# A change to a kernel

A Trainium2 kernel in raw Bass. Each change is traced through the code before it is run; then its result is given, and at the end why.

## The inputs

From the reference program:

~~~python
D_MODEL = 2048
BATCH = 1
SEQ = 256
DEPTH = 1
DEC_BATCH = 8
DEC_SEQ = 8
PAST_LEN = 256
PAGE_SIZE = 128
HEAD_DIM = 128
N_HEADS = D_MODEL // HEAD_DIM
N_ATT_HEADS = N_HEADS // 2
N_GDN_HEADS = N_HEADS - N_ATT_HEADS
W_ATT = N_ATT_HEADS * HEAD_DIM
W_GDN = N_GDN_HEADS * HEAD_DIM
D_IN = 3 * W_ATT + 4 * W_GDN + 2 * N_GDN_HEADS
MOBA_BLOCK = 256
MOBA_TOP_K = 3
Q_CHUNK = 16
GDN_CONV = 4
GDN_CHUNK = 64
D_FF = 256 * ((8 * D_MODEL // 3 + 255) // 256)
FFN_CONV = 3
NUM_BUCKETS = 32
MAX_DISTANCE = 128
EPS = 1e-6
NEG = -1e30
kernel_name = 'hymba_gdn_moba_convffn_step'
_drawn_inputs = setup_inputs
def setup_inputs(seed: int = 0) -> dict:
    key = jax.random.key(seed)
    ks = jax.random.split(key, 24)
    f32 = jnp.float32
    n_pages = PAST_LEN // PAGE_SIZE
    n_pool = (5 * DEC_BATCH * n_pages + 3) // 4
    def nrm(k, shape, s):
        return jax.random.normal(k, shape, f32) * s
    page_table = jax.random.permutation(ks[4], n_pool)[:DEC_BATCH * n_pages].reshape(DEC_BATCH, n_pages).astype(jnp.int32)
    dt = jnp.exp(jax.random.uniform(ks[12], (DEPTH, N_GDN_HEADS), f32, math.log(1e-3), math.log(1e-1)))
    return {
        'x_prompt': nrm(ks[0], (BATCH, SEQ, D_MODEL), 1.0),
        'x_sample': nrm(ks[1], (DEC_BATCH, DEC_SEQ, D_MODEL), 1.0),
        'cache_k': nrm(ks[2], (DEPTH, n_pool, PAGE_SIZE, N_ATT_HEADS, HEAD_DIM), 1.0),
        'cache_v': nrm(ks[3], (DEPTH, n_pool, PAGE_SIZE, N_ATT_HEADS, HEAD_DIM), 1.0),
        'page_table': page_table,
        'state_gdn': nrm(ks[5], (DEPTH, DEC_BATCH, N_GDN_HEADS, HEAD_DIM, HEAD_DIM), 0.1),
        'state_gdn_conv': nrm(ks[6], (DEPTH, DEC_BATCH, GDN_CONV - 1, 3 * W_GDN), 1.0),
        'state_ffn_conv': nrm(ks[7], (DEPTH, DEC_BATCH, FFN_CONV - 1, 2 * D_FF), 1.0),
        'rms_mix_w': 1.0 + nrm(ks[8], (DEPTH, D_MODEL), 0.02),
        'w_in': nrm(ks[9], (DEPTH, D_MODEL, D_IN), D_MODEL ** -0.5),
        'gdn_conv_w': nrm(ks[10], (DEPTH, GDN_CONV, 3 * W_GDN), GDN_CONV ** -0.5),
        'gdn_a_log': jnp.log(jax.random.uniform(ks[11], (DEPTH, N_GDN_HEADS), f32, 1.0, 16.0)),
        'gdn_dt_bias': dt + jnp.log(-jnp.expm1(-dt)),
        'gdn_norm_w': 1.0 + nrm(ks[13], (DEPTH, HEAD_DIM), 0.02),
        'w_out': nrm(ks[14], (DEPTH, D_MODEL, D_MODEL), D_MODEL ** -0.5),
        'rms_ffn_w': 1.0 + nrm(ks[15], (DEPTH, D_MODEL), 0.02),
        'w_up': nrm(ks[16], (DEPTH, D_MODEL, 2 * D_FF), D_MODEL ** -0.5),
        'ffn_conv_w': nrm(ks[17], (DEPTH, FFN_CONV, 2 * D_FF), FFN_CONV ** -0.5),
        'ffn_conv_b': nrm(ks[18], (DEPTH, 2 * D_FF), 0.02),
        'w_down': nrm(ks[19], (DEPTH, D_FF, D_MODEL), D_FF ** -0.5),
        'rel_bias': nrm(ks[20], (NUM_BUCKETS, N_ATT_HEADS), 0.5),
        'final_norm_w': 1.0 + nrm(ks[21], (D_MODEL,), 0.02),
    }
def setup_inputs(seed=0):
    import zlib
    import numpy as np
    out = dict(_drawn_inputs(seed))
    spreads = {}
    factors = {'gdn_norm_w': 6.364, 'rms_ffn_w': 2.745, 'ffn_conv_b': 4.121, 'final_norm_w': 2.765}
    for name, (base, spread) in spreads.items():
        noise = np.random.default_rng([zlib.crc32(name.encode()), seed]).standard_normal(out[name].shape)
        drawn = base * np.exp(spread * noise) if base else spread * noise
        out[name] = jnp.asarray(drawn.astype(out[name].dtype))
    for name, factor in factors.items():
        out[name] = (out[name] * factor).astype(out[name].dtype)
    return out
~~~

## The kernel

This version passes the check below. Parts that the changes do not touch are left out, as marked.

~~~python
import math
import numpy as np
import concourse.bass as bass
from concourse import mybir
F32 = mybir.dt.float32
F32R = mybir.dt.float32r
I32 = mybir.dt.int32
ACT = mybir.ActivationFunctionType
ALU = mybir.AluOpType
AX = mybir.AxisListType
P = 128
DM = 2048
KT = DM // P
SEQ, DB, DT = 256, 8, 8
NS = DB * DT
TOK = SEQ + NS
# ... lines 17 to 21 left out
NBK = 32
NEG = -1e30
EPS = 1e-6
SCALE = P ** -0.5
CQ = 4
CC = 256
RING = 4
BLK = 32
LEVELS = [1, 2, 4, 8, 16]
CONST_COLS = {}
def constants():
    i = np.arange(P)
    c, r = i[None, :], i[:, None]
    parts = {
        "ident": c == r,
        "ones": np.ones((P, P)),
        "upto": r <= c,
        "upto8": (r <= c) & (r // DT == c // DT),
        "same8": r // DT == c // DT,
        "negP": np.where(r <= c, 0.0, NEG),
        "neg8": np.where((r <= c) & (r // DT == c // DT), 0.0, NEG),
        "causal": np.where(c <= r, 0.0, NEG),
        "batch": (r // DT == np.arange(DB)[None, :]),
        "batch4": (r // DT % 4 == np.arange(4)[None, :]),
    }
    own = r % 32 // DT == np.arange(4)[None, :]
    parts["pick"] = np.broadcast_to(np.arange(33)[None, :] == 1, (P, 33))
# ... lines 49 to 54 stand in the diff
    parts["identB"] = cb == rb
    parts["blocks"] = c // BLK == r // BLK
    for s in LEVELS:
        parts[f"lev{s}"] = (rb // (2 * s) == cb // (2 * s)) & (rb // s != cb // s) & (rb < cb)
    m = np.arange(3 * P)
    n = np.maximum(2 * P - 1 - m, 0)
    nf = np.maximum(n, 1).astype(np.float32)
    half = NBK // 2
    large = half + (np.log(nf / np.float32(half)) / np.float32(math.log(128 / half)) * half).astype(np.int32)
    bucket = np.where(n < half, n, np.minimum(large, NBK - 1))
    parts["bucket"] = np.concatenate([bucket[None, :] == np.arange(NBK)[:, None], np.zeros((P - NBK, 3 * P))], 0)
    at = 0
    for k, v in parts.items():
        CONST_COLS[k] = (at, v.shape[1])
        at += v.shape[1]
    return np.concatenate([np.asarray(v, np.float32) for v in parts.values()], 1)
CONSTS = constants()
# ... lines 72 to 111 left out
ROOT_AT = 6
# ... lines 113 to 122 left out
def gdn_steps(g):
# ... lines 124 to 157 left out
    for j in range(2):
        s += [("P", "us", g, j)] + ([("V", "um", g, 1)] if j == 0 else [])
        for h in (2 * j, 2 * j + 1):
            s += (tail[:1] if h == 1 else []) + [("V", "us", g, h), ("G", "so", g, h)]
    if g:
        s += [("P", "gs"), ("A", "gs"), ("G", "gs")]
# ... lines 164 to 166 left out
def att_steps(g):
    s = [("G", "pk", g, 0), ("G", "pk", g, 1)]
    s = s + [("G", "hk", g)] if g else [("G", "hk", g)] + s
    s += [("V", "hk", g), ("P", "hb", g), ("V", "hb", g)]
    for t in range(3):
        s += [("P", "kv", g, t), ("A", "kv", g, t), ("G", "kv", g, t)]
    s += [("G", "pv", g, 2), ("G", "pv", g, 0), ("G", "pv", g, 1), ("G", "pv", g, 3)]
    s += [("P", "S", g, 0), ("V", "S", g, 0), ("A", "E", g, 0)]
    for h in range(4):
        if h < 3:
# ... lines 177 to 201 stand in the diff
def ffn_param_steps():
    s = []
    for r in range(5):
        s += [("P", "fp", r), ("A", "fp", r)]
    return s
# ... lines 207 to 217 stand in the diff
PACE = {"P": 0.85, "A": 1, "V": 1, "G": 1}
SPREAD = {"delta": 1.4, "attention": 1.25}
PARTS = 4
LO_LATER = 8
EARLY_A = ("hk", "hb", "pk", "pv", "kv")
def gdn_first(x, start):
    if x[1] in ("qs", "nr"):
# ... lines 225 to 231 left out
def schedule():
# ... lines 233 to 242 left out
    chain = [(x, ROOT_AT + 1) for x in scalar_steps()]
# ... lines 244 to 256 left out
    at, i = 0, 0
# ... lines 258 to 295 left out
    n, at = {}, {}
# ... lines 297 to 318 left out
def heads(ap, n):
    return ap[:, 0:4 * n].rearrange("p (h n) -> p h n", h=4)
def build(nc, I, O):
# ... lines 322 to 326 left out
        def put(self, name, shape, dt=F32):
            size = 4 * int(np.prod(shape[1:]))
            t = nc.alloc_sbuf_tensor_at(name, shape, dt, offset=self.at)
            self.at += -(-size // 64) * 64
            assert self.at <= top, (name, self.at - top)
            return t
# ... lines 333 to 340 left out
    cst = sp_.put("consts", [P, CONSTS.shape[1]])
    small = sp_.put("small", [P, 704])
# ... lines 343 to 347 left out
    reg = [m.put(f"reg{g}", [P, 12, TOK]) for g in range(2)]
    zz_at = m.at
    zz = m.put("z_gate", [P, 8, TOK])
    work_at = m.at
# ... lines 352 to 370 left out
    S = m.put("state", [P, 4, P])
# ... lines 372 to 389 left out
    ksq = nc.alloc_sbuf_tensor_at("k_squares", [P, 4, TOK], F32, offset=bv_at)
    ssm2 = nc.alloc_sbuf_tensor_at("state_s2", [P, DB, P], F32, offset=xx_at)
    upto_hi = [nc.alloc_sbuf_tensor_at(f"upto_g_hi{i}", [P, 4, P], F32R, offset=o) for i, o in ((0, dec0_at), (1, setat))]
    upto_lo = [nc.alloc_sbuf_tensor_at(f"upto_g_lo{i}", [P, 4, P], F32R, offset=o) for i, o in ((0, kb_at), (1, tk_at))]
    umask = nc.alloc_sbuf_tensor_at("u_mask", [P, 4, P], F32, offset=setat + 4 * 2048)
    w = Span(work_at)
# ... lines 396 to 400 left out
    r0.at = mixer_at + 2 * 4 * DM
# ... lines 402 to 404 left out
    abT = r0.put("ab_t", [P, TOK])
    rsb0 = r0.put("rb_rows", [P, 3 * P])
    a = Span(work_at)
    vt = a.put("v_tok", [P, 3, 4, P])
    kst_at = a.at
    pz = a.put("probs_z", [P, 2, 4 * (P + DT)])
# ... lines 411 to 428 stand in the diff
    fnewT = fm.put("ffn_new_t", [P, 2 * FT, 18])
    hf = fm.put("hid", [P, 2, 2, TOK])
    fue = fm.put("ffn_ext", [P, 2, 2, 338])
    sqb = fm.put("squares", [P, 2, 2, TOK])
    rs2 = fm.put("root", [P, TOK])
    assert fm.at <= zz_at
    frow = nc.alloc_sbuf_tensor_at("ffn_rows", [P, 20, P], F32, offset=zz_at)
    zhi = nc.alloc_sbuf_tensor_at("gated_hi", [P, 8, TOK], F32R, offset=mixer_at + 4 * 4 * TOK)
    zlo = nc.alloc_sbuf_tensor_at("gated_lo", [P, 8, TOK], F32R, offset=zz_at)
    fm = Span(work_at)
# ... lines 439 to 442 left out
    yo = nc.alloc_sbuf_tensor_at("y_rows", [P, 3, DM], F32, offset=yo_at)
# ... lines 444 to 447 left out
    psB = nc.alloc_psum_tensor("ps_small", [P, 4, 512], F32)
    b0, b1, b2, b3 = (psB[:, i, :] for i in range(4))
    def C(name, n=P, m_=None):
        at, width = CONST_COLS[name]
        return cst[0:n, at:at + (width if m_ is None else m_)]
    cols = {}
    at = 0
# ... lines 455 to 463 left out
    def diagonal(ap):
        return ap.rearrange("p (j x) -> p j x", j=4)[:, :, 0:P].rearrange("p j (h t) -> p j h t", h=4)[:, :, :, 0:DT]
# ... lines 466 to 485 left out
    done = {"P": sem("pe_step"), "V": sem("dve_step"), "A": sem("act_step"), "G": sem("pool_step")}
    link_sem = {"V": sem("dve_link"), "A": sem("act_link"), "G": sem("pool_link")}
# ... lines 488 to 492 left out
    rb_out, rb_copied, hk_in, kv_out = sem("rb_out"), sem("rb_copied"), sem("hankel_in"), [sem(f"kv_out{i}") for i in range(2)]
    pk_in = [sem(f"k_pages_in{i}") for i in range(2)]
# ... lines 495 to 500 left out
    fin = {k: sem("fin_" + k) for k in ("sq", "sqs", "ss", "ms", "mt", "mr", "r", "w", "t", "ev", "half", "x7", "y0", "y1", "out", "nt", "ne", "no")}
    links = {"V": 0, "A": 0, "G": 0}
    def link(e, E, ins):
        links[E] += 1
        ins.then_inc(link_sem[E], 1)
        e.wait_ge(link_sem[E], links[E])
    def after(e, *key):
        e.wait_ge(done[key[0]], TALLY[key])
# ... lines 509 to 519 left out
        at = 512 * (q if t < 2 else q % 2)
# ... lines 521 to 561 left out
    with block:
        @block.sync
        def _(sp):
            def load(slot, src, use):
                sp.dma_start(raw[:, slot], src).then_inc(raw_in[slot], 16)
            prompt = I["x_prompt"][0].rearrange("(t p) d -> p t d", p=P)
            sample = I["x_sample"].rearrange("b t d -> (b t) d")
            def x_quarter(q):
                cols_ = slice(512 * q, 512 * q + 512)
                sp.dma_start(xraw[:, 0:2, cols_], prompt[:, :, cols_]).then_inc(x_in[q], 16)
                if q == 0:
                    sp.dma_start(cst[:, 0:P], I["consts"][:, 0:P]).then_inc(ident_in, 16)
                sp.dma_start(xraw[0:NS, 2, cols_], sample[:, cols_]).then_inc(x_in[q], 16)
# ... lines 575 to 582 left out
            sp.dma_start(cst[:, P:], I["consts"][:, P:]).then_inc(consts_in, 16)
# ... lines 584 to 587 left out
            def up_source(i, q):
                pp_, kind, kq = q // 8, (q // 4) % 2, UP_ROWS[q % 4]
                rows = w_up[kq * CQ * P:(kq + 1) * CQ * P, :].rearrange("(k p) n -> p k n", p=P)
# ... lines 591 to 601 left out
            for it in range(NLOOP):
                for t in range(48):
                    half, q = t // 24, t % 24
# ... lines 605 to 623 left out
        def _(act):
            def finish(ins):
                ins.then_inc(done["A"], 1)
            def hi_part(c, slot, use):
                act.wait_ge(raw_in[slot], use * 16 + 16)
                if not isinstance(c, int) or c >= RING:
                    act.wait_ge(mm_done, c - RING + 1)
                act.activation(whi[:, slot], raw[:, slot], ACT.Copy).then_inc(hi_done, 1)
# ... lines 632 to 664 left out
            def step(x):
# ... lines 666 to 743 left out
                elif name == "o":
                    rows = out_rows(k[1])
                    after(act, "P", "os", *k)
                    finish(act.activation(bv[rows].rearrange("p h d -> p (h d)"), b2[rows], ACT.Copy))
                elif name == "oq":
                    rows = out_rows(k[1])
# ... lines 750 to 756 left out
                elif name == "kv":
# ... lines 758 to 764 left out
                    if 3 * g + t >= 2:
                        act.wait_ge(kv_out[t % 2 if g == 0 else (t + 1) % 2], 32 * ((3 * g + t) // 2))
                    if g == 1:
                        act.wait_ge(kv_out[t % 2], 32 * (1 if t == 1 else 2))
                    k_bank, v_bank = (b0, b1) if t == 1 else (b2, b3)
                    act.activation(kst[0:n, (3 * g + t) % 2].rearrange("p h d -> p (h d)"), k_bank[0:n], ACT.Copy)
                    finish(act.activation(vt[0:n, t].rearrange("p h d -> p (h d)"), v_bank[0:n], ACT.Copy))
                elif name == "E":
                    g, h = k
                    after(act, "V", "S", g, h)
                    s_ = sc[:, h % 2]
                    r_ = ast[:, h % 2]
                    act.activation(s_[:, 0:256], s_[:, 0:256], ACT.Exp, bias=r_[:, 0:1], accum_out=r_[:, 2:3])
                    finish(act.activation(s_[:, 256:384], s_[:, 256:384], ACT.Exp, bias=r_[:, 1:2], accum_out=r_[:, 3:4]))
                elif name == "T":
                    g, h = k
                    after(act, "P", "T", g, h)
                    finish(act.activation(pt[:, h % 2], b2[:, 0:384], ACT.Copy))
                elif name == "O":
# ... lines 784 to 792 stand in the diff
                    finish(act.activation(sc[:, q, 0:TOK], sc[:, q, 0:TOK], ACT.Exp, bias=ast[:, q, 0:1], accum_out=ast[:, q, 2:3]))
                elif name == "PT":
# ... lines 795 to 802 stand in the diff
                elif name == "OT":
# ... lines 804 to 814 stand in the diff
                    act.wait_ge(mm_done, FIRST["wg"])
                    after(act, "A", "OT", g, 1)
                    finish(act.activation(xhi[:, 4 * g:4 * g + 4, :], reg[g][:, 0:4, :], ACT.Copy))
                elif name == "fload":
                    act.wait_ge(mm_done, FIRST["wa0"])
                    act.dma_start(frow[0:88, 0:3, :], I["ffn_conv_w"][0].rearrange("m (f c) -> f m c", c=P)).then_inc(fl_in, 16)
                    act.dma_start(frow[0:88, 3, :], I["ffn_conv_b"][0].rearrange("(f c) -> f c", c=P)).then_inc(fl_in, 16)
# ... lines 822 to 824 left out
                elif name == "fp":
                    r = k[0]
                    after(act, "P", "fp", r)
                    finish(act.activation(pF[:, :, 4 * r:4 * r + 4].rearrange("p f j -> p j f"),
                                          psB[:, r % 2, 0:4 * 88].rearrange("p (j f) -> p j f", j=4), ACT.Copy))
# ... lines 830 to 887 left out
            def f_hi(wv, par, pair):
                act.wait_ge(f["h"], wv + 1)
                act.activation(hhi[:, par, 2 * pair:2 * pair + 2, :], hf[:, pair], ACT.Copy).then_inc(f["hhi"], 1)
# ... lines 891 to 902 left out
            for it in range(NLOOP):
                for t in range(48):
                    half, q = t // 24, t % 24
# ... lines 906 to 911 left out
            def new_rows_out(r):
                m_ = min(4, 18 - 4 * r)
                act.wait_ge(fin["nt"], r + 1)
                act.activation(frow[0:88, 4 * r:4 * r + m_, :],
                               psA[0:88, r % 4, 0:m_ * P].rearrange("p (j c) -> p j c", j=m_), ACT.Copy).then_inc(fin["ne"], 1)
# ... lines 917 to 925 left out
            def rows_of_y(q):
                for t in range(3):
                    rows = y_rows(t, q)
                    act.wait_ge(fin["t"], 3 * q + t + 1)
                    act.activation(yo[rows, t, y_cols(t, q)], psA[rows, t, :], ACT.Copy).then_inc(fin["ev"], 1)
# ... lines 931 to 954 left out
            act.activation(yo[:, 1, 0:1024], yo[:, 1, 0:1024], ACT.Copy, scale=root_).then_inc(fin["y1"], 1)
            act.activation(yo[:, 1, 1024:1536], yo[:, 1, 1024:1536], ACT.Copy, scale=root_)
            act.wait_ge(fin["t"], 11)
            act.activation(yo[:, 1, 1536:2048], psA[:, 1, :], ACT.Copy, scale=root_).then_inc(fin["y1"], 1)
        @block.vector
        def _(dve):
            def finish(ins):
                ins.then_inc(done["V"], 1)
            def chain(ins):
                link(dve, "V", ins)
            def tt(out, a_, b_, op):
                return dve.tensor_tensor(out, a_, b_, op)
            def lo_part(c, slot):
                dve.wait_ge(hi_done, c + 1)
                dve.tensor_tensor(wlo[:, slot], raw[:, slot], whi[:, slot].bitcast(F32), ALU.subtract).then_inc(lo_done, 1)
            def evac(n):
                name, p = PAIRS[n]
                bank = 2 * (n % 2)
# ... lines 973 to 980 left out
                if name[0] == "a":
# ... lines 982 to 985 left out
                    tt(reg[g][:, kind * 4 + h:kind * 4 + h + 2, :], two, over_heads(root1, 2), ALU.mult).then_inc(evac_done, 1)
# ... lines 987 to 1012 left out
            def add_pair(m_):
# ... lines 1014 to 1016 left out
                bank = 2 * (n % 2)
                k0 = 2 * out_pair(name, p)
                x = xres[:, k0:k0 + 2, :]
                tt(x, psA[:, bank:bank + 2, 0:TOK], x, ALU.add).then_inc(add_done, 1)
# ... lines 1021 to 1029 left out
            def step(x):
# ... lines 1031 to 1078 left out
                    dve.tensor_copy(sm("ab", P, 0, 32), b1[:, 0:32])
                    chain(dve.tensor_copy(sm("ab", NS, 32, 48), b1[0:NS, 32:48]))
# ... lines 1081 to 1225 left out
                elif name == "oc":
                    g, u = k
                    rows = out_rows(u)
# ... lines 1229 to 1246 left out
                elif name == "o1":
                    u = k[1]
                    rows = out_rows(u)
# ... lines 1250 to 1253 left out
                elif name == "o2":
                    u = k[1]
                    rows = out_rows(u)
# ... lines 1257 to 1273 left out
                elif name == "us":
# ... lines 1275 to 1281 left out
                    bank = h % 2 * 2
# ... lines 1283 to 1287 left out
                elif name == "hb":
# ... lines 1289 to 1297 left out
                    finish(tt(win, win, over_free(C("ownneg"), DT), ALU.add))
                elif name == "S":
                    g, h = k
                    after(dve, "P", "S", g, h)
                    s_ = sc[:, h % 2]
                    b_ = psB[:, h % 2, :]
                    if h == 0:
                        after(dve, "V", "hk", g)
                    dve.scalar_tensor_tensor(out=s_[:, 0:256], in0=b_[:, 0:256], scalar=SCALE, in1=bm[:, h, :],
                                             op0=ALU.mult, op1=ALU.add)
                    chain(dve.scalar_tensor_tensor(out=s_[:, 256:384], in0=b_[:, 256:384], scalar=SCALE,
                                                   in1=bm[:, h, P:2 * P], op0=ALU.mult, op1=ALU.add))
                    dve.tensor_reduce(ast[:, h % 2, 0:1], s_[:, 0:256], AX.X, ALU.max, negate=True)
                    finish(dve.tensor_reduce(ast[:, h % 2, 1:2], s_[:, 256:384], AX.X, ALU.max, negate=True))
                elif name == "N":
                    g, h = k
                    s_ = sc[:, h % 2]
                    after(dve, "A", "E", g, h)
                    r_ = ast[:, h % 2]
                    chain(dve.reciprocal(r_[:, 4:6], r_[:, 2:4]))
# ... lines 1318 to 1339 stand in the diff
                elif name == "SN":
                    q = k[1]
                    after(dve, "A", "SE", *k)
                    chain(dve.reciprocal(ast[:, q, 4:5], ast[:, q, 2:3]))
                    finish(dve.tensor_scalar(sc[:, q, 0:TOK], sc[:, q, 0:TOK], ast[:, q, 4:5], None, ALU.mult))
                elif name == "mg":
                    g = k[0]
                    after(dve, "A", "mg", g)
                    four = slice(4 * g, 4 * g + 4)
                    finish(tt(zlo[:, four, :], zz[:, four, :], zhi[:, four, :].bitcast(F32), ALU.subtract))
                elif name == "ma":
                    g = k[0]
                    after(dve, "A", "ma", g)
                    four = slice(4 * g, 4 * g + 4)
                    finish(tt(xlo[:, four, :], reg[g][:, 0:4, :], xhi[:, four, :].bitcast(F32), ALU.subtract))
# ... lines 1355 to 1387 left out
            def second_mean():
                dve.wait_ge(ssq2, 1)
                dve.tensor_scalar(rs2[:, :], b3[:, 0:TOK], 1.0 / DM, EPS, ALU.mult, ALU.add).then_inc(rms_v, 1)
# ... lines 1391 to 1444 left out
            def f_add(blk, d):
                dve.wait_ge(mm_done, down_start(blk) + d + 1)
                x = xres[:, 2 * d:2 * d + 2, :]
                bank = 2 * (d % 2)
                tt(x, psB[:, bank:bank + 2, 0:TOK], x, ALU.add).then_inc(f["add"], 1)
# ... lines 1450 to 1462 left out
            dve.memset(small[0:1, 0:1], 0.0).then_inc(f["add"], 2)
# ... lines 1464 to 1472 left out
            for it in range(NLOOP):
                for t in range(48):
                    half, q = t // 24, t % 24
# ... lines 1476 to 1505 left out
            for j in range(2):
                if j:
                    dve.wait_ge(mm_done, down_start(NB - 1) + 8)
                else:
                    dve.wait_ge(fin["half"], 1)
                tt(xres[:, 14 + j, :], psB[:, 2 + j, 0:TOK], xres[:, 14 + j, :], ALU.add).then_inc(fin["x7"], 1)
# ... lines 1512 to 1526 left out
            scale(every, 0, slice(0, 1024)).then_inc(fin["y0"], 1)
            scale(every, 0, slice(1024, 1536))
            dve.wait_ge(fin["t"], 10)
            scale(every, 0, slice(1536, 2048), psA[:, 0, :]).then_inc(fin["y0"], 1)
            scale(low, 2, slice(0, 1024)).then_inc(fin["y0"], 1)
            scale(high, 2, slice(0, 512))
            dve.wait_ge(fin["t"], 12)
            scale(high, 2, slice(512, 1024), psA[high, 2, :]).then_inc(fin["y0"], 1)
        @block.tensor
        def _(pe):
            def finish(ins):
                ins.then_inc(done["P"], 1)
# ... lines 1539 to 1555 left out
            def project(c):
# ... lines 1557 to 1573 left out
                bank = 2 * (n % 2)
# ... lines 1575 to 1582 left out
            def turn(out, in_, n):
                return pe.transpose(out, in_, C("ident", n, n))
# ... lines 1585 to 1591 left out
            def step(x):
# ... lines 1593 to 1623 left out
                elif name == "ab":
                    after(pe, "V", "wab")
                    after(pe, "V", "root")
                    for kk_ in range(KT):
                        at = 32 * (kk_ % 4)
                        ins = pe.matmul(b0[at:at + 32, 0:TOK], wabs[:, kk_, :], xres[:, kk_, :], start=kk_ < 4, stop=kk_ >= KT - 4,
                                        skip_group_check=True)
# ... lines 1631 to 1800 left out
                elif name == "ot":
                    n = unit(k[1])[0]
                    rows = out_rows(k[1])
# ... lines 1804 to 1836 left out
                elif name == "gs":
                    pe.wait_ge(new_done, 12)
                    after(pe, "V", "us", 1, 2)
                    rows = gnew[:, :, :].rearrange("p r f -> p (r f)")
# ... lines 1841 to 1863 left out
                elif name == "T":
                    g, h = k
                    after(pe, "V", "N", g, h)
                    if h == 0:
                        after(pe, "A", "kv", g, 2)
                    s_ = sc[:, h % 2]
                    turn(b2[:, 0:P], s_[:, 256:384], P)
                    turn(b2[:, P:2 * P], s_[:, 0:P], P)
                    finish(turn(b2[:, 2 * P:3 * P], s_[:, P:2 * P], P))
                elif name == "O":
                    g, h = k
                    after(pe, "A", "T", g, h)
                    if h:
                        after(pe, "A", "O", g, h - 1)
                    pe.matmul(b3[:, 0:SEQ], vt[:, 0, h, :], pt[:, h % 2, 0:SEQ], start=True, stop=False)
                    finish(pe.matmul(b3[:, P:SEQ], vt[:, 1, h, :], pt[:, h % 2, SEQ:SEQ + P], start=False, stop=True))
                elif name == "hb":
                    g = k[0]
                    after(pe, "V", "hk", g)
                    after(pe, *(("A", "OT", 0, 1) if g else ("V", "oz", 1, 2)))
                    if g == 0:
                        after(pe, "A", "gs")
# ... lines 1886 to 1926 stand in the diff
                    for j in range(4):
                        pe.wait_ge(pv_in[j], 32 * (2 * g + q + 1))
                        for i in range(2):
                            for h in range(4):
                                at = P * j + 32 * h
                                pe.matmul(b3[32 * h:32 * h + 32, 384:512], pz[:, i, at:at + 32], vp[:, j, i, h, :],
                                          start=j == 0 and i == 0, stop=False, skip_group_check=True)
                    for h in range(4):
                        ins = pe.matmul(b3[32 * h:32 * h + 32, 384:512], po[0:NS, 32 * h:32 * h + 32], vt[0:NS, 2, h, :],
                                        start=False, stop=True, skip_group_check=True)
# ... lines 1937 to 1943 stand in the diff
                    if r >= 2:
                        after(pe, "A", "fp", r - 2)
                    for j in range(4):
                        ins = turn(psB[:, r % 2, 88 * j:88 * j + 88], frow[0:88, 4 * r + j, :], 88)
                    finish(ins)
                else:
# ... lines 1950 to 1955 left out
            def up(c, blk, q):
# ... lines 1957 to 1964 left out
                bank = 2 * (pair % 2)
                products(c, q % RING, psA[:, bank:bank + 2, :], UP_ROWS[turn_] * CQ, turn_ == 0, turn_ == 3, xhi, xlo)
            def down(c, blk, d, par, first_tile=None):
# ... lines 1968 to 1971 left out
                bank = 2 * (d % 2)
# ... lines 1973 to 1979 left out
            for it in range(NLOOP):
                for t in range(48):
                    half, q = t // 24, t % 24
# ... lines 1983 to 2038 left out
        def _(pool):
            def finish(ins):
                ins.then_inc(done["G"], 1)
# ... lines 2042 to 2069 left out
            def step(x):
# ... lines 2071 to 2125 left out
                elif name == "so":
                    g, h = k
                    if h == 4:
                        after(pool, "V", "st", g, 1)
                        pool.dma_start(O["sp"][0, 0, 4 * g:4 * g + 4].rearrange("h d e -> d h e"), S[:, :, :]).then_inc(st_out, 16)
                    else:
                        after(pool, "V", "us", g, h)
                        head = STATE_HEADS[h]
                        pool.dma_start(O["ss"][0, :, 4 * g + head].rearrange("b d e -> d b e"), state(head)).then_inc(s_out[head], 16)
                elif name == "gs":
                    after(pool, "A", "gs")
                    rows_p = 72
                    gp_ = O["gcp"][0, 0].rearrange("r (f c) -> (r f) c", c=P)
                    gs_ = O["gcs"][0].rearrange("b r (f c) -> (b r f) c", c=P)
# ... lines 2140 to 2144 left out
                elif name == "rbcopy":
                    pool.wait_ge(rb_out, 16)
                    pool.dma_start(rb_copies, rb_dram.unsqueeze(1).broadcast_to([NH, P, 3 * P])).then_inc(rb_copied, 16)
                elif name == "hk":
                    g = k[0]
                    if g == 0:
                        pool.wait_ge(rb_copied, 16)
# ... lines 2152 to 2158 stand in the diff
                    g, t = k
                    n, c0 = unit(t)
                    after(pool, "A", "kv", g, t)
                    hs = slice(4 * g, 4 * g + 4)
                    for key, tile_ in (("k", kst[0:n, (3 * g + t) % 2]), ("v", vt[0:n, t])):
                        if t < 2:
                            out = O[key + "p"][0, 0, c0:c0 + n, hs]
                        else:
                            out = O[key + "s"][0, :, :, hs].rearrange("b t h d -> (b t) h d")
                        pool.dma_start(out, tile_).then_inc(kv_out[(3 * g + t) % 2], 16)
                elif name in ("pk", "pv"):
                    g, b = k
                    if (g, name, b) == (0, "pk", 0):
                        pool.wait_ge(pt_in, 16)
                    page = [pool.value_load(ptab[0:1, 2 * b + i:2 * b + i + 1], min_val=0, max_val=n_pool - 1) for i in range(2)]
# ... lines 2174 to 2180 stand in the diff
                        if b > 3 or g:
                            after(pool, "P", "PV", *((g, 0) if b > 3 else (0, 1)))
                        cache, tile_, arrived = I["cache_v"], vp, pv_in
                    if (g, name, b) == (0, "pk", 0):
                        after(pool, "V", "um", 1, 1)
                        pool.wait_ge(st_out, 32)
                    elif (g, name, b) == (0, "pv", 2):
                        pool.wait_ge(gs_out, 16 * 7)
                    elif (g, name, b) == (0, "pv", 0):
                        after(pool, "V", "us", 1, 3)
                        for i in range(4):
# ... lines 2192 to 2197 stand in the diff
                    g = k[0]
# ... lines 2199 to 2205 stand in the diff
                    for i in range(2):
                        pool.wait_ge(kv_out[i], 32 * 3)
                    finish(pool.memset(fue[:, :, :, 0:2], 0.0))
                else:
                    raise KeyError(x)
            def square_sum(p, squared, summed):
                pool.wait_ge(squared, p + 1)
# ... lines 2213 to 2216 left out
                    link(pool, "G", pool.tensor_tensor(two[:, 0, :], two[:, 0, :], two[:, 1, :], ALU.add))
# ... lines 2218 to 2266 left out
            for it in range(NLOOP):
                for t in range(48):
                    half, q = t // 24, t % 24
# ... lines 2270 to 2272 left out
            pool.dma_start(O["fcp"][0, 0].rearrange("r (f c) -> f r c", c=P), frow[0:88, 0:2, :]).then_inc(fin["no"], 16)
# ... lines 2274 to 2283 left out
            for i in range(2):
                        pool.wait_ge(kv_out[i], 32 * 3)
# ... lines 2286 to 2288 left out
_OUTS = [("yp", (1, SEQ, DM)), ("ys", (DB, DT, DM)), ("kp", (1, 1, SEQ, NH, P)), ("vp", (1, 1, SEQ, NH, P)),
# ... lines 2290 to 2292 left out
def kernel(**inputs):
# ... lines 2294 to 2298 left out
    I = {n[3:-5]: nc.dram_tensor(n, a.shape, mybir.dt.from_np(a.dtype), kind="ExternalInput").ap() for n, a in arrays.items()}
    O = {n: nc.dram_tensor(f"out_{n}_dram", s, F32, kind="ExternalOutput").ap() for n, s in _OUTS}
# ... lines 2301 to 2303 left out
~~~

## The check

Each version is built for the chip and then run in the instruction-level simulator with its race detector on. The run must end, and the outputs must be finite and agree with the reference within bounds. A version can fail by a data race, a semaphore race, a deadlock, NaN or inf, wrong values, a read of memory that it has not written, or a refusal by the build. The simulator fills memory that was never written with NaN and refuses most reads of bytes that still belong to an earlier tile. The race detector takes semaphore waits and drains, with what follows from them, as order. Queue order serves between TensorE's matmuls and transposes, except in the row-tile case below; on another engine it does not order a compute instruction's write after an earlier compute instruction's read, whatever the distance. It also counts as data races, when nothing orders them, two engines on one PSUM bank and 32-partition quadrant, reads included; two matmuls from different row tiles of one tiling mode into one bank and quadrant; and two Pool instructions in which different Q7 cores both read or both write the same 16 partitions, the cores being counted from each operand's start partition. A wait on an engine's compute instruction covers its earlier compute instructions. Most reads of SBUF or PSUM bytes last written under another tensor's name are refused, padding included.

## Change 1, to the kernel above

~~~diff
--- before.py
+++ after.py
@@ -49,6 +49,7 @@
     parts["norms8"] = r == 32 * (np.arange(8)[None, :] % 4) + np.arange(8)[None, :] // 4
     parts["rep8"] = r == np.arange(32)[None, :] % DT
     parts["own"] = own
+    parts["ownscale"] = np.where(own, SCALE, 0.0)
     parts["ownneg"] = np.where(own, 0.0, NEG)
     cb, rb = np.arange(BLK)[None, :], r % BLK
     parts["four16"] = np.arange(16)[None, :] == r % 32
@@ -177,25 +178,17 @@
             s += [("P", "S", g, h + 1), ("V", "S", g, h + 1)]
         s += [("V", "N", g, h), ("P", "T", g, h), ("A", "T", g, h)] + ([("A", "E", g, h + 1)] if h < 3 else [])
         s += [("P", "O", g, h), ("A", "O", g, h)]
-    s += [("P", "kt", g, 0), ("G", "qz", g), ("A", "kt", g, 0), ("V", "kt", g, 0), ("V", "qz", g, 0)]
-    soft = []
-    for q in range(2):
-        for b in range(4 * q, 4 * q + 4):
-            s += [("P", "SS", g, b)]
-            if b < DB - 2:
-                s += [("G", "pk", g, b + 2)]
-            s += soft[:1]
-            if b < DB - 1:
-                s += [("P", "kt", g, b + 1)] + soft[1:3] + [("A", "kt", g, b + 1), ("V", "kt", g, b + 1)]
-            soft = soft[3:]
-            if b == 3:
-                s += [("V", "SS", g, 0), ("V", "qz", g, 1), ("A", "SE", g, 0), ("V", "SN", g, 0)]
-                soft = [("P", "PT", g, 0), ("A", "PT", g, 0), None,
-                        ("P", "PV", g, 0), ("A", "PV", g, 0), None,
-                        ("P", "OT", g, 0), ("A", "OT", g, 0), None]
-            s = [x for x in s if x]
-            if ("P", "PV", g, 0) in s and ("G", "pv", g, 4) not in s:
-                s += [("G", "pv", g, 4 + j) for j in range(4)]
+    s += [("G", "qz", g), ("A", "qr", g, 0, 0), ("A", "qr", g, 0, 1)]
+    soft = {2: [("P", "PT", g, 0), ("A", "PT", g, 0), ("P", "PV", g, 0), ("A", "PV", g, 0), ("P", "OT", g, 0), ("A", "OT", g, 0)]
+               + [("G", "pv", g, 4 + j) for j in range(4)]}
+    for p in range(DB // 2):
+        for b in (2 * p, 2 * p + 1):
+            s += [("V", "kt", g, b)] + ([("G", "pk", g, b + 2)] if b < DB - 2 else [])
+        if p == 2:
+            s += [("V", "SN", g, 0)]
+        s += [("P", "SS", g, p)] + soft.get(p, [])
+        if p == 1:
+            s += [("V", "SS", g, 0), ("A", "qr", g, 1, 0), ("A", "SE", g, 0), ("A", "qr", g, 1, 1)]
     s += [("V", "SS", g, 1), ("A", "SE", g, 1), ("V", "SN", g, 1), ("P", "PT", g, 1), ("A", "PT", g, 1), ("P", "PV", g, 1),
           ("A", "PV", g, 1), ("P", "OT", g, 1), ("A", "OT", g, 1)]
     return s
@@ -207,11 +200,11 @@
 LENGTH = {
     "P": {"nr": 14, "np": 6, "cg": 5, "kk": 12, "tk": 6, "tv": 6, "pl": 11, "dx": 13, "ph": 6, "dh": 9, "pf": 8, "df": 9, "u": 9,
           "os": 12, "ot": 6, "gs": 7,
-          "ks": 9, "us": 12, "sh": 11, "kv": 12, "S": 11, "O": 12, "kt": 10, "hb": 6, "SS": 6, "PT": 4, "PV": 16, "OT": 2, "ab": 30},
-    "A": {"sc2": 25, "sc5": 24, "ab": 10, "qs": 15, "nc": 8, "pl": 8, "o": 10, "oq": 3, "kv": 16, "E": 14, "SE": 9, "gs": 10, "kt": 8, "PT": 9, "fp": 22},
+          "ks": 9, "us": 12, "sh": 11, "kv": 12, "S": 11, "O": 12, "hb": 6, "SS": 13, "PT": 4, "PV": 16, "OT": 2, "ab": 30},
+    "A": {"sc2": 25, "sc5": 24, "ab": 10, "qs": 15, "nc": 8, "pl": 8, "o": 10, "oq": 3, "kv": 16, "E": 14, "SE": 9, "gs": 10, "qr": 16, "PT": 9, "fp": 22},
     "V": {"sc1": 11, "sc3": 50, "sc4": 15, "ss": 0, "gt": 5, "dm": 15, "dc": 1, "kk": 20, "kq": 9, "tk": 0, "bv": 0,
           "o2": 13, "oz": 1, "dx": 15, "dh": 4, "df": 17, "dg": 6, "ks": 8, "st": 0, "oc": 18, "o1": 0, "um": 0, "us": 33, "hk": 8,
-          "S": 16, "N": 9, "SS": 15, "SN": 7, "kt": 8, "hb": 12, "qz": 3},
+          "S": 16, "N": 9, "SS": 26, "SN": 7, "kt": 14, "hb": 12},
     "G": {"rn": 5, "or": 3, "so": 0, "si": 0, "gs": 0, "zm": 8, "zv": 0, "kv": 0, "pk": 0, "pv": 0, "hk": 110, "mk": 14, "xd": 0, "qz": 0},
 }
 AHEAD = {"P": 0, "A": -1, "V": -1, "G": -4}
@@ -411,18 +404,19 @@
     kst = nc.alloc_sbuf_tensor_at("k_tok", [P, 2, 4, P], F32, offset=kst_at)
     po = a.put("probs_own", [P, P])
     ktp_at = a.at
-    ktp = a.put("k_t_past", [P, 4, 2 * P])
+    a.put("k_t_past", [P, 4, 2 * P])
     bm = nc.alloc_sbuf_tensor_at("bias_q", [P, 4, 2 * P], F32, offset=ktp_at)
     bs = a.put("bias_s", [P, 2 * P + 96])
     sc = a.put("scores", [P, 2, 384])
     pt_at = a.at
     pt = a.put("probs_t", [P, 2, 384])
-    qz = nc.alloc_sbuf_tensor_at("q_z", [P, 4 * (P + DT)], F32, offset=pt_at)
     kp = a.put("k_pages", [P, 2, 2, 4, P])
     vp_at = a.at
     vp = a.put("v_pages", [P, 4, 2, 4, P])
     ob = a.put("o_tok", [P, P])
-    ast = a.put("att_small", [P, 2, 8])
+    ast = small[:, 640:656].rearrange("p (a b) -> p a b", a=2)
+    qr = [nc.alloc_sbuf_tensor_at("q_rep0", [P, 4, 4, BLK], F32, offset=pt_at), a.put("q_rep1", [P, 4, 4, BLK])]
+    kT = nc.alloc_sbuf_tensor_at("k_t_blocks", [P, 2, (ktp_at - work_at) // 4], F32, offset=work_at)
     gst = nc.alloc_sbuf_tensor_at("gdn_new_rows", [P, 6, P], F32, offset=ue_at)
     fm = Span(mixer_at)
     pF = fm.put("ffn_params_t", [P, 2 * FT, 20])
@@ -784,9 +778,15 @@
                     g, h = k
                     after(act, "P", "O", g, h)
                     finish(act.activation(reg[g][:, h, 0:SEQ], b3[:, 0:SEQ], ACT.Copy))
-                elif name == "kt":
-                    after(act, "P", "kt", *k)
-                    finish(act.activation(ktp[:, :, 0:P], heads(b0, P), ACT.Copy))
+                elif name == "qr":
+                    g, q, half = k
+                    after(act, "A", "O", g, 3)
+                    if g:
+                        after(act, "P", "SS", 0, 3)
+                    for i in (2 * half, 2 * half + 1):
+                        for d in range(4):
+                            ins = act.activation(qr[q][32 * i:32 * i + 32, d], reg[g][32 * d:32 * d + 32, 0:4, SEQ + 32 * q:SEQ + 32 * q + 32], ACT.Copy)
+                    finish(ins)
                 elif name == "SE":
                     q = k[1]
                     after(act, "V", "SS", *k)
@@ -795,8 +795,8 @@
                     after(act, "P", "PT", *k)
                     after(act, "G", "qz", k[0])
                     for i in range(2):
-                        act.activation(diagonal(pz[:, i, :]), b3[:, i * P:i * P + P].rearrange("p (h j t) -> p j h t", h=4, j=4), ACT.Copy)
-                    finish(act.activation(po[0:NS, :], b3[0:NS, 256:384], ACT.Copy))
+                        act.activation(diagonal(pz[:, i, :]), b0[:, 256 + i * P:384 + i * P].rearrange("p (h j t) -> p j h t", h=4, j=4), ACT.Copy)
+                    finish(act.activation(po[0:NS, :], b1[0:NS, 256:384], ACT.Copy))
                 elif name == "PV":
                     after(act, "P", "PV", *k)
                     finish(act.activation(ob[:, :], b3[:, 384:512], ACT.Copy))
@@ -804,11 +804,11 @@
                     g, q = k
                     after(act, "P", "OT", *k)
                     finish(act.activation(reg[g][:, 0:4, SEQ + 32 * q:SEQ + 32 * q + 32],
-                                          b3[:, 0:P].rearrange("p (h s) -> p h s", h=4), ACT.Copy))
+                                          b3[:, 256:384].rearrange("p (h s) -> p h s", h=4), ACT.Copy))
                 elif name == "mg":
                     g = k[0]
                     after(act, "V", "oz", g, 2)
-                    after(act, "P", "SS", 0, DB - 1)
+                    after(act, "P", "SS", 0, 3)
                     finish(act.activation(zhi[:, 4 * g:4 * g + 4, :], zz[:, 4 * g:4 * g + 4, :], ACT.Copy))
                 elif name == "ma":
                     g = k[0]
@@ -1318,22 +1318,26 @@
                     dve.tensor_scalar(s_[:, 0:256], s_[:, 0:256], r_[:, 4:5], None, ALU.mult)
                     finish(dve.tensor_scalar(s_[:, 256:384], s_[:, 256:384], r_[:, 5:6], None, ALU.mult))
                 elif name == "kt":
-                    after(dve, "P", "kt", *k)
-                    finish(dve.tensor_copy(ktp[:, :, P:2 * P], heads(b1, P)))
-                elif name == "qz":
-                    g, q = k
-                    after(dve, "G", "qz", g)
-                    if q:
-                        after(dve, "P", "SS", g, 3)
-                    finish(dve.tensor_copy(diagonal(qz), reg[g][:, 0:4, SEQ + 32 * q:SEQ + 32 * q + 32]
-                                           .rearrange("p h (j t) -> p j h t", j=4)))
+                    g, b = k
+                    dve.wait_ge(pk_in[b % 2], 64 * (DB // 2 * g + b // 2 + 1))
+                    if b == 0:
+                        after(dve, "A", "O", g, 3)
+                        for i in range(2):
+                            dve.wait_ge(kv_out[i], 32 * ((2, 1), (3, 3))[g][i])
+                    elif b > 1:
+                        after(dve, "P", "SS", g, b // 2 - 1)
+                    finish(dve.transpose(kT[:, b % 2, 0:1024], kp[:, b % 2].rearrange("p i h d -> p (i h d)")))
                 elif name == "SS":
                     g, q = k
-                    after(dve, "P", "SS", g, 4 * q + 3)
+                    after(dve, "P", "SS", g, 2 * q + 1)
                     after(dve, "V", "hb", g)
                     o_ = 2 * P + 32 - 32 * q
-                    dve.scalar_tensor_tensor(out=sc[:, q, 0:256], in0=b2[:, 0:256], scalar=SCALE, in1=bs[:, 0:256],
-                                             op0=ALU.mult, op1=ALU.add)
+                    past, total = (ap.rearrange("p (a x) -> p a x", a=4) for ap in (sc[:, q, 0:256], bs[:, 0:256]))
+                    for j in range(4):
+                        at = CONST_COLS["ownscale"][0] + j
+                        chain(dve.scalar_tensor_tensor(out=past, in0=psB[:, 0:4, 64 * j:64 * j + 64],
+                                                       scalar=cst[:, at:at + 1], in1=total, op0=ALU.mult, op1=ALU.add))
+                        total = past
                     chain(dve.scalar_tensor_tensor(out=sc[:, q, 256:TOK], in0=b2[:, 256:TOK], scalar=SCALE,
                                                    in1=bs[:, o_:o_ + NS], op0=ALU.mult, op1=ALU.add))
                     finish(dve.tensor_reduce(ast[:, q, 0:1], sc[:, q, 0:TOK], AX.X, ALU.max, negate=True))
@@ -1886,41 +1890,34 @@
                     for h in range(4):
                         ins = pe.matmul(b2[32 * h:32 * h + 32, 0:P + DT], C("rep8"), bm[:, h, 0:P + DT], start=True, stop=True)
                     finish(ins)
-                elif name == "kt":
-                    g, b = k
-                    pe.wait_ge(pk_in[b % 2], 32 * (DB // 2 * g + b // 2 + 1))
-                    if b == 0:
-                        after(pe, "A", "O", g, 3)
-                    else:
-                        after(pe, "A", "kt", g, b - 1)
-                        after(pe, "V", "kt", g, b - 1)
-                    for i, bank in ((0, b0), (1, b1)):
-                        for h in range(4):
-                            ins = turn(bank[:, h * P:(h + 1) * P], kp[:, b % 2, i, h, :], P)
-                    finish(ins)
                 elif name == "SS":
-                    g, b = k
-                    q, j = b // 4, b % 4
-                    after(pe, "A", "kt", g, b)
-                    after(pe, "V", "kt", g, b)
-                    if j == 0:
-                        after(pe, "V", "qz", g, q)
+                    g, p = k
+                    q, half = p // 2, p % 2
+                    after(pe, "V", "kt", g, 2 * p + 1)
+                    if p == 3:
+                        after(pe, "A", "OT", g, 0)
+                    if half == 0:
+                        after(pe, "A", "qr", g, q, 1)
                         if q:
                             after(pe, "V", "SS", g, 0)
                         for h in range(4):
                             pe.matmul(b2[32 * h:32 * h + 32, 256:TOK], reg[g][:, h, SEQ + 32 * q:SEQ + 32 * q + 32],
                                       reg[g][:, 4 + h, SEQ:TOK], start=True, stop=True)
-                    for h in range(4):
-                        ins = pe.matmul(b2[32 * h:32 * h + 32, 0:256], qz[:, P * j + 32 * h:P * j + 32 * h + 32], ktp[:, h, :],
-                                        start=j == 0, stop=j == 3, skip_group_check=True)
+                    keys = kT[:, :, 0:1024].rearrange("p s (i h d) -> p s i h d", i=2, h=4)
+                    for d in range(4):
+                        for h in range(4):
+                            for i in range(4):
+                                rows = slice(32 * i, 32 * i + 32)
+                                ins = pe.matmul(psB[32 * h:32 * h + 32, i, P * half:P * half + P], qr[q][rows, d, h, :],
+                                                keys[rows, :, :, h, 32 * d:32 * d + 32], start=d == 0, stop=d == 3)
                     finish(ins)
                 elif name == "PT":
                     q = k[1]
                     after(pe, "V", "SN", *k)
                     after(pe, *(("A", "OT", k[0], 0) if q else ("A", "O", k[0], 3)))
-                    turn(b3[:, 0:P], sc[:, q, 0:P], P)
-                    turn(b3[:, P:2 * P], sc[:, q, P:2 * P], P)
-                    finish(turn(b3[0:NS, 2 * P:3 * P], sc[:, q, 2 * P:TOK], P))
+                    turn(b0[:, 256:384], sc[:, q, 0:P], P)
+                    turn(b0[:, 384:512], sc[:, q, P:2 * P], P)
+                    finish(turn(b1[0:NS, 256:384], sc[:, q, 2 * P:TOK], P))
                 elif name == "PV":
                     g, q = k
                     after(pe, "A", "PT", g, q)
@@ -1937,7 +1934,7 @@
                     finish(ins)
                 elif name == "OT":
                     after(pe, "A", "PV", *k)
-                    finish(turn(b3[:, 0:P], ob[:, :], P))
+                    finish(turn(b3[:, 256:384], ob[:, :], P))
                 elif name == "fp":
                     r = k[0]
                     pe.wait_ge(fl_in, 16 * (2 + DB))
@@ -2152,7 +2149,7 @@
                         pool.wait_ge(s_out[2], 32)
                         after(pool, "P", "us", 1, 1)
                     else:
-                        after(pool, "P", "SS", 0, DB - 1)
+                        after(pool, "P", "SS", 0, 3)
                     src = bass.AP(rb_copies.tensor, 4 * g * P * 3 * P + P - 1, [[3 * P - 1, P], [P * 3 * P, 4], [1, 2 * P]])
                     pool.dma_start(bm[:, :, :], src).then_inc(hk_in, 16)
                 elif name == "kv":
@@ -2174,7 +2171,7 @@
                     if name == "pk":
                         slot = b % 2
                         if b > 1 or g:
-                            after(pool, "P", "kt", *((g, b - 2) if b > 1 else (0, DB - 2 + b)))
+                            after(pool, "V", "kt", *((g, b - 2) if b > 1 else (0, DB - 2 + b)))
                         cache, tile_, arrived = I["cache_k"], kp, pk_in
                     else:
                         slot = b % 4
@@ -2192,6 +2189,11 @@
                             pool.wait_ge(s_out[i], 32)
                     for i in range(2):
                         src = cache[0].rearrange("n s h d -> n s (h d)")[bass.DynSlice(page[i], 1), :, 512 * g:512 * g + 512]
+                        if name == "pk":
+                            for s_ in range(2):
+                                half = src.rearrange("a (b s y) c -> (a b) s y c", b=2, s=2)[:, s_]
+                                pool.dma_start(kp[64 * i:64 * i + 64, slot, s_].rearrange("p h d -> p (h d)"), half).then_inc(arrived[slot], 16)
+                            continue
                         pool.dma_start(tile_[:, slot, i].rearrange("p h d -> p (h d)"), src.rearrange("a s c -> (a s) c"))\
                             .then_inc(arrived[slot], 16)
                 elif name == "qz":
@@ -2199,7 +2201,6 @@
                     after(pool, "A", "O", g, 3)
                     for i in range(2):
                         pool.wait_ge(kv_out[i], 32 * ((2, 1), (3, 3))[g][i])
-                    pool.memset(qz[:, :], 0.0)
                     finish(pool.memset(pz[:, :, :], 0.0))
                 elif name == "fz":
                     after(pool, "V", "ma", 1)
~~~

### Trace

1. Hunks in order.
- Consts: `ownscale`, 4 columns.
- `att_steps`: PE and ACT `kt` and V `qz` go; A `qr` and V `kt` come; P `SS` runs per pair p = 0..3.
- `LENGTH`: pacing.
- SBUF: `ktp` and `qz` go; `ast` moves to `small[:, 640:656]`; `qr[0]` at `pt_at`, `qr[1]` new, `kT` at `work_at`.
- ACT: `qr` copies; `PT` reads b0, b1; `OT` reads `b3[:, 256:384]`; `mg` waits on `SS` 0,3.
- DVE: `kt` transposes `kp` into `kT` (`pk_in`, `kv_out`); `SS` sums four windows of banks 0 to 3.
- PE: `SS` writes four banks from 32-row tiles; `PT` and `OT` move.
- Pool: `hk` and `pk` waits renamed; four DMAs per `pk`; the `qz` memset goes.

2. What does `kT` overlay? `vt` takes 6144 bytes, `pz` 4352, `po` 512, so `ktp_at - work_at` = 11008, one `kT` slot. Slot 0 columns 0:1024 are bytes 0..4096, that is `vt[:, 0:2]`. Slot 1 is bytes 11008..15104, exactly `bm`. `vt[0:NS, 2]` starts at 4096 and survives for `PV`; `pz` and `po` are untouched.
Can `kt` overwrite unread data? At b = 0 `after(dve, "A", "O", g, 3)` follows P `O` 3, the last PE reader of `vt[:, 0:2]`, and covers the earlier P `hb` and V `S` 3, the readers of `bm`. The stores of `vt`: g = 0 gives `kv_out` = (64, 32), g = 1 gives (96, 96), equal to `32 * ((2, 1), (3, 3))`. b = 1 sits behind these waits on the DVE sequencer.
For g = 1, `hk` refills `bm` after `after(pool, "P", "SS", 0, 3)`, the last reader of `kT`. The waits at the head of A `kv`, which rewrites `vt`, are left out.

3. `pk_in`. Each `pk` issues 2 × 2 DMAs of 16, so 64. Waits: b = 0, 1 need 64; b = 2 needs 128; g = 0, b = 7 needs 256; g = 1, b = 7 needs 512. `pk` b+2 waits on V `kt` b, which itself waited for the full previous count, so a later batch cannot fill an earlier wait. `pk` 1,0 and 1,1 wait on `kt` 0,6 and 0,7, the same slots. Some of the last pool waits of the kernel are left out.

4. Layout. `kp` partition 64i+32b+y, index s, holds token 64b+32s+y of page i; source [2, 32, 512] and destination [64, 512] hold the same count. The Trainium skill, "VectorE: DVE Perf Modes", states that the DVE transposes 32×32 blocks only, and that the result goes to SBUF. So quadrant a = 2i+b of `kT` holds feature 32d+r on row r, at column (s, h, 32d+y). `qr[q][32i.., d, h, :]` holds the matching 32 features for 32 tokens, in every quadrant. The moving operand is 2·2·32 = 128 columns (slot, s, y), landing at `P * half`. Batch j = 2·half+slot therefore owns columns 64j:64j+64 of bank a, and `past` index 64a+32s+y is the key position. `ownscale` keeps rows with `r % 32 // DT == j` and multiplies the others by 0; those are finite scores, since both halves are written before `after(dve, "P", "SS", g, 2 * q + 1)`. The values match the old sum.

5. Matmul operands and flags. Both operands start at partition 32i, the output at 32h. The Trainium skill, "TensorE: Matmul & The Clock Gate", allows tile positions 0/32/64/96 that match these starts. Row tile i writes bank i only, so among the `SS` matmuls no bank and quadrant sees two row tiles of the 32×32 mode. The own-token matmul into `b2[.., 256:TOK]` contracts over 128 rows, another tiling mode, and other columns.
Each (h, i) pair is one group in its own bank and quadrant, opened at d = 0 and closed at d = 3. The Trainium skill, "PSUM — Partial Sum Buffer", states that a first matmul clears bits, not data, over its bank and quadrants, and that groups in different quadrants are independent. So p = 1 leaves columns 0:128 and 256:320 intact. The old line carried `skip_group_check=True` for groups interleaved across quadrants and the new one does not; how that check treats quadrants the Trainium skill does not say. The printed flags are correct.

6. Bank conflicts, now that `SS` uses all four banks.
- p = 0: `kt` 1 covers V `S` (b0, b1) and V `hb`; A `qr` 0,1 covers A `T` (b2) and A `O` (b3).
- V `SS` 0 reads after P `SS` 1; ACT runs only `qr` and `SE`, both SBUF.
- p = 2: `after(pe, "V", "SS", g, 0)`.
- P `PT` 0 writes b0 256:512 and b1 256:384; A `PT` waits on it, which covers `SS` 2. P `PV` writes b3 after A `PT`; P `OT` follows A `PV`. All of these columns are at or above 256, clear of the scores in 0:128.
- p = 3: `after(pe, "A", "OT", g, 0)` covers the ACT reads of b0, b1 and b3.
- V `SS` 1 follows P `SS` 3; P `PT` 1 waits on V `SN` 1; P `hb` 1 waits on A `OT` 0,1.
The placement of `fp` (b0, b1) comes from `schedule`, which is left out.

7. `qr`. `qr[0]` is 2048 bytes inside the 3072 of `pt`; `after(act, "A", "O", g, 3)` follows the last P `O` read of `pt`. Halves 0 and 1 write quadrants 0..3 for d = 0..3, the whole tile, before `after(pe, "A", "qr", g, q, 1)`. For g = 1 the rewrite waits on P `SS` 0,3, and A `T` rewrites `pt` after a later PE step. A `OT` overwrites the `reg` columns that `qr` read on the same engine; the chain `qr` → P `SS` → P `OT` → A `OT` orders it for both q. `qr[1]` adds 2048 bytes and `ast` frees 64. `top`, the delta-rule buffers under `qr[1]` and the column map of `small` are left out.

8. DVE neighbours. Each new `scalar_tensor_tensor` has one PSUM tensor input, and its SBUF inputs start at partition 0. Each is wrapped in `chain`, so trip j+1 reads `past` after trip j has finished, and the reduce follows a chained write. `kt` b > 1 waits on `SS` b//2 − 1: b = 2, 3 on p = 0, b = 6, 7 on p = 2, the readers of both slots.

9. Removed waits. PE `kt` carried `pk_in`, A `O` 3 and the previous `kt` copies; the first two moved to V `kt`, and step 6 covers the banks. V `qz` carried G `qz` and `SS` 3; A `PT` keeps `after(act, "G", "qz", k[0])` for `pz`.

10. Cycles. DVE order: kt0..3, SS0, kt4, kt5, SN0, kt6, kt7, SS1. ACT order: qr00, qr01, qr10, SE0, qr11, PT, PV, OT. Pool issues `pk` 6 and 7 before `pv` 4, which blocks on P `PV` 0. P `SS` 2 needs kt5, qr11 and V `SS` 0, all listed earlier. P `SS` 3 needs kt7 and A `OT` 0, also earlier. Every wait points backwards in the list.

11. Weighing. No fault follows from the printed lines. The open points rest on unseen code: a refusal over the dropped `skip_group_check` or over 2048 more bytes, then an overlap under `qr[1]` or `ast`. The riskiest new access is P `SS` 3 writing b0, b1 and b3 while ACT evacuates `PT`, `PV` and `OT`; `after(pe, "A", "OT", g, 0)` closes it. The version is expected to pass.

Verdict before the run: it passes the check (chance of passing: 60 in 100).

### Result

The version passed the check.

## Why change 1 passed

A near version failed with a data race:

~~~text
PsumBankConflict: PSUM bank conflict (core 0): PE WRITE(ps_small) and the earlier Activation READ(ps_small) both use PSUM bank 4, partitions 0-31, and nothing orders them: the earlier instruction is Activation instruction #324 and engine PE is only synchronized with Activation instructions through #321.
Prior Instruction I-2078 : ACT Activation out=[dt.float32@probs_z_108_set+544:[[1088, 128], [136, 4], [32, 4], [1, 8]]] in=[dt.float32@ps_small_set+384:[[2048, 128], [8, 4], [32, 4], [1, 8]], 0, 1, 0] func=ActivationFunctionType.Copy 
[cut]
~~~

From that version to this one:

~~~diff
--- before.py
+++ after.py
@@ -180,6 +180,6 @@
         s += [("P", "O", g, h), ("A", "O", g, h)]
     s += [("G", "qz", g), ("A", "qr", g, 0, 0), ("A", "qr", g, 0, 1)]
-    soft = {2: [("P", "PT", g, 0), ("A", "PT", g, 0)],
-            3: [("P", "PV", g, 0), ("A", "PV", g, 0), ("P", "OT", g, 0), ("A", "OT", g, 0)] + [("G", "pv", g, 4 + j) for j in range(4)]}
+    soft = {2: [("P", "PT", g, 0), ("A", "PT", g, 0), ("P", "PV", g, 0), ("A", "PV", g, 0), ("P", "OT", g, 0), ("A", "OT", g, 0)]
+               + [("G", "pv", g, 4 + j) for j in range(4)]}
     for p in range(DB // 2):
         for b in (2 * p, 2 * p + 1):
@@ -1895,4 +1895,6 @@
                     q, half = p // 2, p % 2
                     after(pe, "V", "kt", g, 2 * p + 1)
+                    if p == 3:
+                        after(pe, "A", "OT", g, 0)
                     if half == 0:
                         after(pe, "A", "qr", g, q, 1)
~~~

After the change, P `SS` writes `psB[32 * h:32 * h + 32, i, P * half:P * half + P]` for i = 0..3, all four small banks, while ACT evacuates `PT`, `PV` and `OT` from b0, b1 and b3. The check and the Trainium skill, "PSUM — Partial Sum Buffer", agree on the rule: two engines on one bank and quadrant need ordering, even on disjoint columns.

The exposed trip is p = 3. It has half = 1, so the `qr` wait is skipped, and `kt` 7 reaches back only to `SS` 2. `after(pe, "A", "OT", g, 0)` closes it: a wait on A `OT` covers ACT's earlier `PT` and `PV` reads.

The near version lacks that wait. Its message names I-2078, the copy into `probs_z` from `ps_small` at +384. That is A `PT` at i = 1, reading `b0[:, 384:512]`. PE is synchronized with ACT only through #321, not #324. The PE write is not printed; it is likely the first matmul of `SS` 3, into b0 partitions 0-31, columns 128:256.

The other hunk moves `PV` and `OT` from `soft[3]` into `soft[2]`, ahead of `SS` 3. With them left behind it, the new wait would likely form a cycle (not run). The simulator pass settles nothing about the chip.

The trace in hindsight. The forecast was right. Step 6 decided it: for p = 3 it named `after(pe, "A", "OT", g, 0)` as covering ACT's reads of b0, b1 and b3, the line the near version lacks. No step that the forecast rests on is found false; step 1 lists V `kt` as coming, though the old `att_steps` already held it and only its body and place changed. Several steps rested on left-out lines: step 2 (the waits at the head of A `kv`), step 3 (some of the last pool waits), step 6 (the placement of `fp`) and step 7 (`top`, the buffers under `qr[1]`, the column map of `small`). Step 5 left the dropped `skip_group_check` open. The pass settles these for the check: the flags and the 2048 added bytes are accepted, and no overlap under `qr[1]` or `ast` is reported.

To carry over. When a change spreads a matmul's output over more PSUM banks, list every ScalarE and VectorE access to each of those banks and quadrants, whatever the columns. Find the wait that orders each one on every loop trip, including trips where a conditional wait such as `if half == 0` is skipped.
